# A change to a kernel

A Trainium2 kernel in raw Bass. Each change is traced through the code before it is run; then its result is given, and at the end why.

## The inputs

From the reference program:

~~~python
D_MODEL = 1024
BATCH = 1
SEQ = 512
DEPTH = 2
D_BRANCH = 512
M_HEADS = 4
M_HEAD_DIM = D_BRANCH // M_HEADS
M_CHUNK = 64
M_CONV = 4
R_BLOCKS = 8
R_BLOCK_DIM = D_BRANCH // R_BLOCKS
R_CONV = 4
R_C = 8.0
A_HEADS = 8
A_HEAD_DIM = D_BRANCH // A_HEADS
IDX_HEADS = 8
IDX_DIM = 64
TOPK_MAX = 256
Q_BLOCK = 128
ROPE_THETA = 10000.0
D_FF = 3 * D_MODEL
FFN_CONV = 3
EPS = 1e-6
IN_SPLITS = (
    2 * D_BRANCH,
    D_BRANCH,
    D_BRANCH,
    M_HEADS,
    M_HEADS,
    D_BRANCH,
    D_BRANCH,
    D_BRANCH,
    D_BRANCH,
    D_BRANCH,
    IDX_HEADS * IDX_DIM,
    IDX_DIM,
    IDX_HEADS,
    3 * D_MODEL,
)
N_IN = sum(IN_SPLITS)
CHUNK = 64
D_RWKV = D_MODEL // 2
HEAD_SIZE = 64
N_HEADS = D_RWKV // HEAD_SIZE
D_DECAY_LORA = max(32, int(round(1.8 * D_MODEL ** 0.5 / 32)) * 32)
D_AAA_LORA = max(32, int(round(1.8 * D_MODEL ** 0.5 / 32)) * 32)
D_MV_LORA = max(32, int(round(0.7 * D_MODEL ** 0.5 / 32)) * 32)
D_POOL = D_MODEL // 2
N_MOD = 6 * D_MODEL
def setup_inputs(seed=0):
    out = dict(first_inputs(seed))
    for name, value in second_inputs(seed + 1).items():
        if name != "x":
            out[name + "_2"] = value
    return out
def setup_inputs(seed=0):
    import zlib
    import numpy as np
    out = dict(_drawn_inputs(seed))
    spreads = {}
    factors = {'mlstm_conv_b': 5.5,
     'mlstm_i_bias': 64.0,
     'mlstm_norm': 5.305,
     'rglru_b_a': 44.713,
     'rglru_b_x': 23.775,
     'ffn_conv_b': 3.239,
     'norm_final': 2.729,
     'v_down_2': 2.987,
     'mu_v_2': 7.021,
     'w_up_2': 8.0,
     'a0_2': 8.0,
     'v0_2': 64.0,
     'v_up_2': 2.956,
     'k_k_2': 15.22,
     'k_a_2': 4.192,
     'lnx_g_2': 10.987,
     'lnx_b_2': 60.595,
     'pool_scale_2': 9.388,
     'norm_ffn': 4.118,
     'norm2_g_2': 3.491}
    for name, (base, spread) in spreads.items():
        noise = np.random.default_rng([zlib.crc32(name.encode()), seed]).standard_normal(out[name].shape)
        drawn = base * np.exp(spread * noise) if base else spread * noise
        out[name] = __import__('jax').numpy.asarray(drawn.astype(out[name].dtype))
    for name, factor in factors.items():
        out[name] = (out[name] * factor).astype(out[name].dtype)
    return out
~~~

## The kernel

This version passes the check below. Parts that the changes do not touch are left out, as marked.

~~~python
import math
from collections import namedtuple
from contextlib import ExitStack, contextmanager
import numpy as np
import concourse.bass as bass
from concourse import mybir
FP32 = mybir.dt.float32
FP32R = mybir.dt.float32r
ALU = mybir.AluOpType
ACT = mybir.ActivationFunctionType
AX = mybir.AxisListType
P = 128
D = 1024
S = 512
# ... lines 15 to 31 left out
CH = 64
NCH = S // CH
# ... lines 34 to 38 left out
def constants():
    p = np.arange(P)[:, None]
    c = np.arange(P)[None, :]
    q = p % CH
    f = np.arange(CH)[None, :]
# ... lines 44 to 48 left out
    cols["blockones"] = (p // CH == c // CH)
# ... lines 50 to 71 left out
class Core:
    MOST = 156
    LASTING = ("ring_", "down_")
    def __init__(self, nc, ctx):
        self.nc, self.ctx = nc, ctx
        self.sems, self.used, self.idle, self.made = {}, [], {}, 0
    def sb(self, name, shape, dt=FP32):
        return self.ctx.enter_context(self.nc.sbuf_tensor(name, shape, dt))
    def sem(self, name):
# ... lines 81 to 85 left out
        if name not in self.used and not name.startswith(self.LASTING):
            self.used.append(name)
        return self.sems[name]
    @contextmanager
    def stage(self):
        with self.nc.Block() as block:
            yield block
        nums = sorted(self.sems[name].num for name in self.used)
        first = [n for n in nums if n - 1 not in nums]
        last = [n for n in nums if n + 1 not in nums]
        for a, b in zip(first, last):
            self.nc.gpsimd.sem_clear(range(a, b + 1))
        for name in self.used:
            self.idle[name] = self.sems.pop(name)
        self.used = []
# ... lines 101 to 105 left out
NormSems = namedtuple("NormSems", "x squared pair summed mean root rstd spread normed hi lo")
class Ring:
    def __init__(self, core):
        self.core = core
# ... lines 110 to 119 left out
    def load(self, sp, u, parts):
        for s in (0, 1):
            if not (isinstance(u, int) and u == 0):
                sp.wait_ge(self.split[s], u)
            for n, (dst, src) in enumerate(parts[s]):
                sp.dma_start(dst, src).then_inc(self.extra[s] if n else self.loaded[s], 16)
    def round(self, act, u, s, view, n_extra):
# ... lines 127 to 131 left out
        self.core.nc.scalar.activation(view(self.hi[:, s]), view(self.raw[:, s]), ACT.Copy)\
# ... lines 133 to 138 left out
class Section:
    def __init__(self, name, pairs, src, view=None, dmas=(1, 1)):
        self.name, self.pairs, self.src, self.dmas = name, pairs, src, dmas
        self.view = view or ((lambda b: b), (lambda b: b))
class Schedule:
# ... lines 144 to 155 left out
    def load_pair(self, sp, sec, i):
        self.ring.load(sp, self.u0[sec.name] + i, [sec.src(i, s) for s in (0, 1)])
# ... lines 158 to 174 left out
    def load(self, sp, names, more=True):
        at = [s.name for s in self.sections].index(names[0])
        secs = self.sections[at:at + len(names)]
        after = self.sections[at + len(names):at + len(names) + 1] if more else []
        for n, sec in enumerate(secs):
# ... lines 180 to 183 left out
            elif sec.pairs > 2:
# ... lines 185 to 193 left out
class Kernel:
    SQ, NTMP, RSTD, ROWS = 17, 12, 14, 27
# ... lines 196 to 204 left out
        self.core = core = Core(nc, ctx)
# ... lines 206 to 212 left out
        self.arena = core.sb("arena", [P, 52, S])
# ... lines 214 to 216 left out
        self.ps = ctx.enter_context(nc.psum_tensor("banks", [P, 8, S], FP32))
# ... lines 218 to 227 left out
    def col(self, name, j=0):
# ... lines 229 to 237 left out
        nc, core, ps = self.nc, self.core, self.ps
# ... lines 239 to 305 left out
    def norm_sems(self, tag):
        sem = self.core.sem
        return NormSems(sem(tag + "x_added"), sem(tag + "squared"), sem(tag + "pair_added"), sem(tag + "summed"),
                        sem(tag + "mean"), sem(tag + "root"), sem(tag + "rstd"), sem(tag + "spread"),
                        sem(tag + "normed"), sem(tag + "act_hi"), sem(tag + "act_lo"))
    def sq(self, i):
        return self.arena[:, self.SQ + i % 4, :]
    def square_act(self, act, n, i, m, pairs=True):
        if i >= 4:
            if not pairs:
                act.wait_ge(n.summed, i - 3)
            elif i % 2:
# ... lines 318 to 321 left out
        self.nc.scalar.activation(self.sq(i), self.x[:, m, :], ACT.Square).then_inc(n.squared, 1)
    def pair_dve(self, dve, n, j):
        dve.wait_ge(n.squared, 2 * j + 2)
        self.nc.vector.tensor_tensor(self.sq(2 * j), self.sq(2 * j), self.sq(2 * j + 1), ALU.add)\
            .then_inc(n.pair, 1)
    def sum_columns(self, pe, n, i, cols, first, last):
# ... lines 328 to 330 left out
        for t in range(ST):
            ins = self.nc.tensor.matmul(self.ps[:, 4 + t, 0:w], self.sq(i)[:, t * P:t * P + P], cols,
# ... lines 333 to 342 left out
    def spread_pe(self, pe, n, rstd, bank, wait=True):
# ... lines 344 to 351 left out
    def root_act(self, act, n, j=0):
        act.wait_ge(n.mean, j + 1)
        self.nc.scalar.activation(self.token_cols(j), self.token_cols(j), ACT.Sqrt).then_inc(n.root, 1)
    def rstd_dve(self, dve, n):
# ... lines 356 to 358 left out
        dve.wait_ge(n.root, 1)
        self.nc.vector.reciprocal(r, r).then_inc(n.rstd, 1)
    def normalise_act(self, act, n, shift=None):
        for k in range(KD):
            act.wait_ge(n.normed, k + 1)
            src = self.arena[:, self.NTMP + k % 2, :]
            if shift is None:
                i = self.nc.scalar.activation(self.hi[:, k, :], src, ACT.Copy)
            else:
                i = self.nc.scalar.activation(self.hi[:, k, :], src, ACT.Identity, bias=shift(k))
# ... lines 369 to 408 left out
    def tiles(self, a, n):
        return self.arena[:, a:a + n, :]
# ... lines 411 to 413 left out
    def tiles(self, a, n):
        return self.arena[:, a:a + n, :]
# ... lines 416 to 418 left out
    def merge(self, srcs, gate, acc_at, prod_at, out, first_bank=None, last_gates=None):
        nc, core, ring, ps, A = self.nc, self.core, self.ring, self.ps, self.arena
# ... lines 421 to 425 left out
        merged, used = sem("merged"), sem("branch_bank_free")
# ... lines 427 to 429 left out
        def act_part(act):
            for b in range(n_br):
                if b == 2:
                    act.wait_ge(ring.done[1], u + 1)
                dst = self.hi[:, 4 * (b % 2):4 * (b % 2) + 4, :]
                if b or not first_made:
                    nc.scalar.activation(dst, self.tiles(srcs[b], 4), ACT.Copy).then_inc(y_hi, 1)
# ... lines 437 to 445 left out
        def pe_part(pe):
            for b in range(n_br):
# ... lines 448 to 451 left out
                for s in (0, 1):
# ... lines 453 to 455 left out
                    for t in range(4):
                        m = 4 * s + t
                        if b:
                            pe.wait_ge(used, 8 * (b - 1) + m + 1)
                        elif first_made:
# ... lines 461 to 471 left out
        def dve_part(dve):
            def lo_of(b):
                dve.wait_ge(y_hi, b + 1 - first_made)
                hl = slice(4 * (b % 2), 4 * (b % 2) + 4)
                nc.vector.tensor_tensor(self.lo[:, hl, :], self.tiles(srcs[b], 4),
# ... lines 477 to 480 left out
            for b in range(n_br):
                for m in range(KD):
# ... lines 483 to 490 left out
                    if b == 0:
                        nc.vector.tensor_tensor(acc[:, m, :], ps[:, m, :], g, ALU.mult).then_inc(used, 1)
                    else:
                        nc.vector.tensor_tensor(prod[m % 2], ps[:, m, :], g, ALU.mult).then_inc(used, 1)
# ... lines 495 to 506 left out
        def bank_ready(pe, m):
            pe.wait_ge(used, 8 * (n_br - 1) + m + 1)
        def first_done(eng):
            eng.wait_ge(used, KD)
        return MergeParts(pe_part, act_part, dve_part, bank_ready, first_done)
class Outer:
# ... lines 513 to 530 left out
    def hi(self, act, i, s):
        self.k.nc.scalar.activation(self.k.hi[:, self.at(i, s), :], self.source(i, s), ACT.Copy).then_inc(self.hi_ok, 1)
# ... lines 533 to 537 left out
    def slot_pe(self, pe, i, s, first):
# ... lines 539 to 544 left out
        for kk in range(width):
            op = self.base + 2 * s + kk
            for m in range(KD):
# ... lines 548 to 554 left out
                elif kk == width - 1 and m == KD - 1:
                    ins.then_inc(ring.done[s], 1)
    def last_pe(self, pe, between):
# ... lines 558 to 562 left out
        for n, m in enumerate(self.order):
            cols = slice(m * P, m * P + P)
            for kk in (0, 1):
# ... lines 566 to 570 left out
                elif n == KD - 1 and kk == 1:
                    ins.then_inc(ring.done[s], 1)
                elif kk == 1:
# ... lines 574 to 576 left out
        last = self.pairs - 1
# ... lines 578 to 673 left out
    def norm_twice(self, nxt):
        k, n, last_u = self.k, self.n, self.u0 + self.pairs
        ps, nc = k.ps, k.nc
# ... lines 677 to 700 left out
        def dve_part(dve):
# ... lines 702 to 711 left out
            dve.wait_ge(n.root, 1)
# ... lines 713 to 719 left out
            dve.wait_ge(n.root, 2)
# ... lines 721 to 733 left out
class First(Kernel):
# ... lines 735 to 737 left out
    MQ, MK, MO, RX, RG, MV, GATES, HID = 28, 32, 36, 40, 44, 48, 28, 28
# ... lines 739 to 808 left out
    def top_rounds(self, dve, qt, r0, r1):
        A, w, best = self.arena, (qt + 1) * P, self.small[:, 0:8]
        total = A[:, self.SC + qt, 0:w]
        left = A[:, self.SC, 2 * P:2 * P + w] if qt == 1 else A[:, self.AV + 2, 0:w]
        for r in range(r0, r1):
            src = total if r == 0 else left
            self.nc.vector.max(best, src)
            dve.drain()
            self.nc.vector.match_replace(left, best, src, TAKEN)
# ... lines 818 to 820 left out
    def branch_inputs(self, n, rope_dram, small_dram, before, after=None, raw=None):
        nc, core, ring, ps, A = self.nc, self.core, self.ring, self.ps, self.arena
# ... lines 823 to 848 left out
        rows_ok, aw_t = sem("gate_rows"), sem("index_weights_t")
# ... lines 850 to 961 left out
        turn_bank = [4, 5, 6, 5]
        def turn_pe(pe, h):
# ... lines 964 to 966 left out
            elif h == 3:
                pe.wait_ge(yt_used, 2)
            for tt in range(ST):
                last = nc.tensor.transpose(ps[:, turn_bank[h], tt * P:tt * P + P], num[:, h * ST + tt, :],
# ... lines 971 to 975 left out
        def late_turns_dve(dve):
            for h in (3, 2):
                dve.wait_ge(yt, h + 1)
                ts_(A[:, self.YA + h, :], ps[:, turn_bank[h], :], self.col("mlstm_norm", h), None, ALU.mult)\
# ... lines 980 to 1036 left out
        def rope_act(act, i, u_, b):
            self.wait_tile(act, u_, b)
            act.wait_ge(turn_used, i)
            for q in range(4):
                ins = nc.scalar.activation(turned[b % 2][32 * q:32 * q + 32, :],
                                           ps[32 * swapped(q):32 * swapped(q) + 32, b, :], ACT.Copy)
# ... lines 1043 to 1052 left out
        def pad_act(act, i, u_, b):
# ... lines 1054 to 1056 left out
            nc.scalar.activation(pad[b % 2][:, 3:3 + S], ps[:, b, :], ACT.Copy).then_inc(ring.bank_free[b], 1)
# ... lines 1058 to 1085 left out
        def act_part(act):
# ... lines 1087 to 1089 left out
            for q in range(4):
                ins = nc.scalar.activation(turned[1][32 * q:32 * q + 32, :],
                                           ps[32 * swapped(q):32 * swapped(q) + 32, 1, :], ACT.Copy)
            ins.then_inc(turn_ok, 1)
            act.wait_ge(ring.done[1], um + 1)
            nc.scalar.activation(R0, ps[32:36, 3, :], ACT.Copy)
            nc.scalar.activation(R1, ps[0:4, 3, :], ACT.Copy)
            nc.scalar.activation(aw_rows, ps[64:72, 3, :], ACT.Copy)
# ... lines 1098 to 1136 left out
            for b in range(4):
                self.wait_tile(act, u["mv"], 3)
                nc.scalar.activation(A[:, self.MV + b, :], ps[:, b, :], ACT.Copy).then_inc(ring.bank_free[b], 1)
# ... lines 1140 to 1183 left out
            for h in (0, 1):
# ... lines 1185 to 1189 left out
                nc.scalar.activation(A[:, self.YA + h, :], ps[:, turn_bank[h], :], ACT.Copy,
                                     scale=self.col("mlstm_norm", h)).then_inc(yt_used, 1)
            for b in range(4):
                self.wait_tile(act, u["av"], 3)
                nc.scalar.activation(A[:, self.AV + b, :], ps[:, b, :], ACT.Copy).then_inc(ring.bank_free[b], 1)
        tt_, ts_, stt_ = nc.vector.tensor_tensor, nc.vector.tensor_scalar, nc.vector.scalar_tensor_tensor
        def rope_dve(dve, i, dst, b):
            dve.wait_ge(turn_ok, i)
            tt_(dst, ps[:, b, :], cos, ALU.mult).then_inc(ring.bank_free[b], 1)
            tt_(turned[b % 2], turned[b % 2], sin, ALU.mult)
            dve.drain()
            tt_(dst, dst, turned[b % 2], ALU.add).then_inc(turn_used, 1)
# ... lines 1202 to 1241 left out
        def conv_dve(dve, i, b, w, j, dst, taps, jw):
            dve.wait_ge(pad_ok, i)
            src = pad[b % 2]
            ts_(dst, src[:, 0:S], self.col(w + "_w", jw), self.col(w + "_b", j), ALU.mult, ALU.add)
            for t in range(1, taps):
                dve.drain()
                ins = stt_(dst, src[:, t:t + S], self.col(w + "_w", jw + t * self.conv_tiles[w]), dst,
# ... lines 1249 to 1457 left out
    def gates_attention(self):
        nc, core, ring, ps, A = self.nc, self.core, self.ring, self.ps, self.arena
# ... lines 1460 to 1475 left out
        def gate_steps(pe, first, count):
            for q in range(first, first + count):
# ... lines 1478 to 1488 left out
                elif i == 5 and b == 3 and k in (1, 3):
# ... lines 1490 to 1519 left out
        def att_pe(pe, n0):
            qt = order[n0]
            for h in range(A_HEADS):
# ... lines 1523 to 1528 left out
                elif n0:
# ... lines 1530 to 1557 left out
        def att_act(act, n0):
            qt = order[n0]
            n = (qt + 1) * P
            for h in range(A_HEADS):
# ... lines 1562 to 1568 left out
                nc.scalar.activation(prob_t[c % 2][:, 0:n], ps[:, 5, 0:n], ACT.Copy).then_inc(pt_ok, 1)
# ... lines 1570 to 1574 left out
            def sigmoid():
                act.wait_ge(gate_out, b)
                gates = self.tiles(self.GATES + a, b - a)
# ... lines 1578 to 1582 left out
            if n0 == 3:
                act.wait_ge(heads_used, 2)
                act.wait_ge(heads_left, 2)
                for s in (0, 1):
                    act.wait_ge(spent, s + 1)
                    nc.scalar.activation(self.hi[:, 2 * s:2 * s + 2, :], self.tiles(self.YA + 2 * s, 2), ACT.Copy)\
# ... lines 1589 to 1608 left out
        def att_dve(dve, n0):
# ... lines 1610 to 1635 left out
            if n0 == 3:
                for s in (0, 1):
                    dve.wait_ge(half_hi, s + 1)
                    nc.vector.tensor_tensor(self.lo[:, 2 * s:2 * s + 2, :], self.tiles(self.YA + 2 * s, 2),
# ... lines 1640 to 1663 left out
    def ffn_up(self, n, ada, mod_at, params, down):
        adav = ada.rearrange("(k p) n -> p k n", p=P)
        ada_w, acc, sums = self.tiles(0, KD), self.arena[:, 20, :], 8
# ... lines 1667 to 1669 left out
        nc, core, ring, ps, A = self.nc, self.core, self.ring, self.ps, self.arena
# ... lines 1671 to 1694 left out
        def act_part(act):
            act.wait_ge(pad_zero, 1)
            def turn(i):
                act.wait_ge(ada_used, i + 1)
                act.dma_start(ada_w, adav[:, :, bass.ds(i * 512, 512)]).then_inc(ada_in, 16)
                for t in (0, 1):
                    self.wait_tile(act, i + u, t)
                    nc.scalar.activation(pad[t][:, 3:3 + S], ps[:, t, :], ACT.Copy)\
# ... lines 1703 to 1716 left out
        def dve_part(dve):
# ... lines 1718 to 1732 left out
            def condition(i):
                dve.wait_ge(ada_in, i * 16 + 16)
                nc.vector.tensor_scalar(acc, ada_w[:, 0, :], c_act[:, 0:1], None, ALU.mult)
                for k in range(1, KD):
                    dst = acc if k < KD - 1 else \
                        A[:, bass.ds(i + sums, 1), :].rearrange("p a n -> p (a n)")
                    dve.drain()
                    ins = nc.vector.scalar_tensor_tensor(dst, ada_w[:, k, :], c_act[:, k:k + 1], acc,
                                                         ALU.mult, ALU.add)
                ins.then_inc(ada_used, 1)
            def product(i, t):
                dve.wait_ge(gelu_ok, i * 2 + (t + 1))
                self.wait_tile(dve, i + u, 2 + t)
                dst = A[:, bass.ds(i * 2 + (self.HID + t), 1), :].rearrange("p a n -> p (a n)")
                nc.vector.tensor_tensor(dst, ps[:, 2 + t, :], g[t], ALU.mult).then_inc(ring.bank_free[2 + t], 1)
# ... lines 1748 to 1766 left out
        def bank_ready(pe, m):
            if m < 4:
                pe.wait_ge(ring.bank_free[m], u + LAST + 1)
            elif m == 4:
                pe.wait_ge(mod_ok, 1)
            elif m == 5:
# ... lines 1773 to 1775 left out
    def front(self, nxt, ada, mod_at):
        A = self.arena
        out = Outer(self, "o_", "w_out", 2, lambda i, s: self.tiles(8 + 4 * i + 2 * s, 2), base=4)
        def first_bank(pe, m):
            if m == 5:
                pe.wait_ge(self.core.sem("y_t_used"), 4)
            elif m == 6:
# ... lines 1783 to 1824 left out
        inputs = nxt.branch_inputs(down.n, rope_scratch, small_dram, lambda sp: sp.wait_ge(down.lo_ok, down.slots))
        return joined(Parts(lambda sp: nxt.load_first(sp, "misc"), *norm[1:]), inputs)
    def back_scan(self, nxt, pool_w, lora_w, v_first):
        down = self.down
        down.settle()
        x_final = self.core.sem("x_final")
        norm, final_x = down.norm_twice(nxt)
        return joined(Parts(lambda sp: nxt.load_first(sp, "lora"), *norm[1:]),
                      nxt.inputs(down.n, pool_w, lora_w, lambda sp: sp.wait_ge(x_final, 1), final_x),
                      nxt.prepare(v_first), nxt.scan())
class Second(Kernel):
    R, K, V, B, KK, G, GG, YB = 0, 4, 8, 12, 16, 20, 24, 28
# ... lines 1837 to 1843 stand in the diff
        self.l = l
        part = lambda at, n: self.small[:, at:at + n]
        self.mod, self.mod_all = part(64 + 48 * l, 48), part(192 + 48 * l, 48)
        self.gs1, self.gs2 = (part(176, 8), part(288, 8)) if l else (part(160, 8), part(168, 8))
        self.sum_cols = part(192, 16).rearrange("p (m c) -> p m c", c=2)
    def gain1(self, k):
        return self.gs1[:, k:k + 1]
    def shift1(self, k):
        return self.mod[:, k:k + 1]
    def gain2(self, k):
        return self.gs2[:, k:k + 1]
# ... lines 1855 to 1909 left out
    def inputs(self, n, pool_w, lora_w, x_final, final_x=None):
        nc, core, ring, ps, A = self.nc, self.core, self.ring, self.ps, self.arena
# ... lines 1912 to 1915 left out
        tmp = [A[:, self.TMP, :], A[:, self.TMP + 1, :]]
# ... lines 1917 to 1925 left out
        def shift_act(act, n, u_, b):
            self.wait_tile(act, u_, b)
            act.wait_ge(shift_ok, n)
            nc.scalar.activation(pad[b % 2][:, W:W + S], ps[:, b, :], ACT.Copy).then_inc(ring.bank_free[b], 1)
            act.drain().then_inc(pad_ok, 1)
        def shift_dve(dve, n, b, mu, dst):
# ... lines 1932 to 1936 left out
            nc.vector.scalar_tensor_tensor(dst, tmp[b % 2], mu, z, ALU.mult, ALU.add).then_inc(shift_ok, 1)
        def pool_out(act, g):
            act.wait_ge(pool_prod, g + 1)
            nc.scalar.activation(A[:, self.YB + g, :], ps[:, 4 + g, :], ACT.Copy,
                                 scale=self.col("pool_scale", g)).then_inc(pool_read, 1)
        u_l = u["lora"]
        def sp_part(sp):
# ... lines 1944 to 1956 left out
            sp.dma_start(self.kept_pool, self.tiles(self.YB, 4)).then_inc(pool_kept, 16)
# ... lines 1958 to 1984 left out
        def pool_step(act, g):
# ... lines 1986 to 1989 left out
            nc.scalar.activation(pad[0][:, W:W + S], ps[:, g, :], ACT.Copy).then_inc(ring.bank_free[g], 1)
# ... lines 1991 to 1993 left out
        def rkv_act(act, i):
            for b in range(4):
                self.wait_tile(act, i + u["rkv"], b)
                act.wait_ge(shift_ok, i * 4 + (b + 4))
                nc.scalar.activation(pad[b % 2][:, W:W + S], ps[:, b, :], ACT.Copy)\
# ... lines 1999 to 2024 left out
        def pool_dve(dve, g):
# ... lines 2026 to 2028 left out
            src, bufs = pad[0], [pad[1], wide]
            for step in range(g + 1):
                dst = bufs[step % 2]
                nc.vector.tensor_tensor(dst[:, W:W + S], src[:, W:W + S],
                                        src[:, W - 2 ** step:W - 2 ** step + S], ALU.add)
                dve.drain()
                src = dst
            ic = self.c("inv_count")[:, 16 * g:16 * g + 16]
            nc.vector.tensor_tensor(out[:, 0:16], src[:, W:W + 16], ic, ALU.mult)
            dve.drain()
            nc.vector.tensor_tensor(out[:, 0:16], out[:, 0:16], pad[0][:, W:W + 16], ALU.subtract)
            nc.vector.scalar_tensor_tensor(out[:, 16:S], src[:, W + 16:W + S], 1.0 / 2 ** (g + 1),
                                           pad[0][:, W + 16:W + S], ALU.mult, ALU.subtract)
            dve.drain().then_inc(pooled_ok, 1)
        def rkv_dve(dve, i):
            for b in range(4):
                at = i * 4 + (self.R + b)
                dst = A[:, at, :] if isinstance(i, int) else A[:, bass.ds(at, 1), :].rearrange("p a n -> p (a n)")
                at = i * 4 + (mu_row + b)
                mu = self.cols[:, mu_buf, at:at + 1] if isinstance(i, int) else self.cols[:, mu_buf, bass.ds(at, 1)]
                shift_dve(dve, i * 4 + (b + 8), b, mu, dst)
                if b % 2:
                    self.schedule.lo(dve, i + (u["rkv"] + 1), b // 2)
        def dve_part(dve):
# ... lines 2053 to 2058 left out
            nc.vector.memset(reset.rearrange("p (c t) -> p c t", t=CH)[:, :, 0:1], 0.0)
# ... lines 2060 to 2074 left out
    def prepare(self, v_first):
        nc, core, ring, ps, A = self.nc, self.core, self.ring, self.ps, self.arena
        u = self.u0["gates_b"]
        sem = core.sem
        w_in_s, act0, x_kept, pool_kept = sem("lora_w_in"), sem("lora_act"), sem("x_kept"), sem("pool_kept")
        shift_ok = sem("shift_ok")
        vf_in, lora_ps, dec, aa, gg, vv = (sem("v_first_in"), sem("lora_ps"), sem("decay_sig"), sem("a_sig"),
                                           sem("g_out"), sem("v_sig"))
        sq_ok, ss, root, rk_ok, bonus, bv_ok = (sem("key_sq"), sem("key_ss"), sem("key_root"), sem("rk"),
                                                sem("bonus"), sem("bonus_used"))
        cum, exps, lora_v, used = sem("cum"), sem("exps"), sem("lora_v"), sem("column_used")
        t_ok, t_used = sem("tm_turned"), sem("tm_used")
        WUA, GU0, GUV = (A[:, self.LW + j, :] for j in range(3))
        L0, L1, L2 = (A[:, self.LORA + j, :] for j in range(3))
        T = [A[:, self.TMP + j, :] for j in range(4)]
        reset = A[:, self.RESET, :]
# ... lines 2091 to 2096 stand in the diff
            if self.l == 0:
                sp.wait_ge(shift_ok, 17)
                sp.dma_start(v_first, self.tiles(self.V, 4)).then_inc(vf_in, 16)
            else:
                sp.dma_start(self.tiles(self.VF, 4), v_first).then_inc(vf_in, 16)
            self.load(sp, ["gates_b", "gates_a"])
            sp.wait_ge(vf_in, 16)
        def gate_pe(pe, q):
            i, b = divmod(q, 4)
            s, t = divmod(b, 2)
            if t == 0:
                pe.wait_ge(ring.split[s], u + i + 1)
            pe.wait_ge(ring.bank_free[b], u + i)
            wh, wl = (v[:, s].rearrange("p (k n) -> p k n", k=KD)[:, :, t * P:t * P + P] for v in (ring.hi, ring.lo))
            for k in range(KD):
                last = three_pass(nc, ps[:, b, :], (wh[:, k], wl[:, k]), (self.hi[:, k, :], self.lo[:, k, :]),
                                  k == 0, k == KD - 1)
            last.then_inc(ring.done[s] if t else ring.tile[s], 1)
        def pe_part(pe):
# ... lines 2116 to 2121 stand in the diff
                if j:
                    pe.wait_ge(root, j)
                    pe.wait_ge(bv_ok, j)
                    pe.wait_ge(gg, j)
                nc.tensor.matmul(ps[:, 4, :], WUA[0:64, c], L0[0:64, :], start=True, stop=True)
                nc.tensor.matmul(ps[:, 5, :], WUA[64:128, c], L0[64:128, :], start=True, stop=True)
                nc.tensor.matmul(ps[:, 6, :], GU0[:, c], L1, start=True, stop=False)
                nc.tensor.matmul(ps[:, 6, :], GUV[0:32, c], L2[0:32, :], start=False, stop=True).then_inc(lora_ps, 1)
                if self.l:
                    if j:
# ... lines 2132 to 2149 stand in the diff
                    for pr in range(NP):
                        for h in (0, 1):
# ... lines 2152 to 2158 stand in the diff
            i, b = divmod(q, 4)
            self.wait_tile(act, u + i, b)
            if q == 0:
                act.wait_ge(x_kept, 16)
            if q == 8:
                act.wait_ge(pool_kept, 16)
            nc.scalar.activation(self.gate_tile(q), ps[:, b, :], ACT.Sigmoid).then_inc(ring.bank_free[b], 1)
        def act_part(act):
            for j in range(4):
                act.wait_ge(lora_ps, j + 1)
                if j:
                    act.wait_ge(used, j)
                nc.scalar.activation(T[0], ps[:, 4, :], ACT.Sigmoid, bias=self.col("w0", j)).then_inc(dec, 1)
                nc.scalar.activation(A[:, self.B + j, :], ps[:, 5, :], ACT.Sigmoid, bias=self.col("a0", j))\
                    .then_inc(aa, 1)
                if self.l:
                    act.wait_ge(lora_v, j + 1)
# ... lines 2176 to 2183 stand in the diff
                nc.scalar.activation(T[2], ps[:, 4, :], ACT.Sqrt).then_inc(root, 1)
                act.wait_ge(cum, j + 1)
# ... lines 2186 to 2199 stand in the diff
        def dve_part(dve):
            ts_, tt_, stt_ = nc.vector.tensor_scalar, nc.vector.tensor_tensor, nc.vector.scalar_tensor_tensor
            dve.drain()
            if self.l:
                dve.wait_ge(vf_in, 16)
            for j in range(4):
                r, kx, v, b, kk, g, vf = (A[:, x + j, :] for x in (self.R, self.K, self.V, self.B, self.KK,
                                                                   self.G, self.VF))
                ts_(kk, kx, self.col("k_k", j), None, ALU.mult)
                dve.drain()
                tt_(T[2], kk, kk, ALU.mult).then_inc(sq_ok, 1)
# ... lines 2211 to 2214 left out
                if self.l:
                    tt_(X0, vf, v, ALU.subtract)
                    dve.drain()
                    dve.wait_ge(vv, j + 1)
# ... lines 2219 to 2221 left out
                dve.drain().then_inc(cum, 1)
# ... lines 2223 to 2230 left out
                dve.wait_ge(root, j + 1)
# ... lines 2232 to 2239 left out
                tt_(A[:, self.BV + j, :], ps[:, 5, :], v, ALU.mult).then_inc(bv_ok, 1)
                dve.wait_ge(exps, j + 1)
                dve.drain()
                tt_(r, r, T[0], ALU.mult)
                k3, e3 = (y.rearrange("p (c t) -> p c t", t=CH) for y in (kk, T[0]))
                tt_(k3[:, :, 1:CH], k3[:, :, 1:CH], e3[:, :, 0:CH - 1], ALU.mult)
                tt_(kx, kx, T[1], ALU.mult)
                tt_(b, b, T[1], ALU.mult)
                nc.vector.tensor_copy(egl[:, 8 * j:8 * j + 8].unsqueeze(2), e3[:, :, CH - 1:CH])
                dve.drain().then_inc(used, 1)
# ... lines 2250 to 2257 left out
    def scan(self):
        nc, core, ps, A = self.nc, self.core, self.ps, self.arena
# ... lines 2260 to 2272 left out
        wide = lambda m: m.unsqueeze(1).to_broadcast([P, 8, CH])
        as3 = lambda v: v.rearrange("p (u n) -> p u n", n=CH)
        LEVELS = (2, 4, 8, 16, 32)
        units = [(cc, pr, h) for cc in (0, 1) for pr in range(NP) for h in (0, 1)]
        pairs = [(pr, h) for pr in range(NP) for h in (0, 1)]
        cols = lambda cc, pr: slice((cc * NP + pr) * CH, (cc * NP + pr) * CH + CH)
        LAST = len(LEVELS) - 1
        def y_pairs(g, cc, pr):
            tok = slice((2 * g + cc) * CH, (2 * g + cc) * CH + CH)
            for h in (0, 1):
                q, col, o, yb = self.halves(h), cols(cc, pr), slice(pr * CH, pr * CH + CH), 3 + cc
                nc.tensor.matmul(ps[q, yb, o], A[q, self.R + pr, tok], state[cc][q, o], start=True, stop=False)
                nc.tensor.matmul(ps[q, yb, o], PKT[q, col], A[q, self.V_TM + g, col], start=False, stop=False)
                last = nc.tensor.matmul(ps[q, yb, o], PBT[q, col], U[cc][q, o], start=False, stop=True)
            return last
        def pe_part(pe):
            def products(g, bank, part=units):
                for cc, pr, h in part:
                    q, col = self.halves(h), (cc * NP + pr) * CH
                    tok = slice((2 * g + cc) * CH, (2 * g + cc) * CH + CH)
                    r, k, b, kk = (A[q, x + pr, tok] for x in (self.R, self.K, self.B, self.KK))
                    lhs, rhs_ = ((b, kk), (kk, b), (k, kk), (k, r), (b, r))[bank]
                    last = nc.tensor.matmul(ps[q, bank, col:col + CH], lhs, rhs_, start=True, stop=True)
# ... lines 2296 to 2302 left out
            for g in range(4):
                for n, lv in enumerate(LEVELS):
                    for cc in (0, 1):
# ... lines 2306 to 2314 left out
                        for pr, h in pairs:
                            q, col, o = self.halves(h), cols(cc, pr), slice(pr * CH, pr * CH + CH)
# ... lines 2317 to 2319 left out
                    for cc in (0, 1):
                        pe.wait_ge(w_ok, 10 * g + 2 * n + cc + 1)
                        for pr, h in pairs:
                            q, col, o = self.halves(h), cols(cc, pr), slice(pr * CH, pr * CH + CH)
                            ot = slice(256 + pr * CH, 256 + pr * CH + CH)
# ... lines 2325 to 2332 left out
                for cc in (0, 1):
                    c = 2 * g + cc
                    tok = slice(c * CH, c * CH + CH)
                    pe.wait_ge(s_ok, c + 1)
                    for pr, h in pairs:
                        q, col, o = self.halves(h), cols(cc, pr), slice(pr * CH, pr * CH + CH)
                        nc.tensor.matmul(ps[q, 5, o], A[q, self.KK + pr, tok], state[cc][q, o],
                                         start=True, stop=False)
                        last = nc.tensor.matmul(ps[q, 5, o], AKT[q, col], A[q, self.V_TM + g, col],
# ... lines 2342 to 2345 left out
                    elif g < 3:
                        products(g + 1, 0)
                    pe.wait_ge(r_ok, c + 1)
                    for pr, h in pairs:
                        q, o = self.halves(h), slice(pr * CH, pr * CH + CH)
                        last = nc.tensor.matmul(ps[q, 6, o], XX[cc][q, 256 + pr * CH:256 + pr * CH + CH],
# ... lines 2352 to 2357 left out
                    elif g < 3:
                        products(g + 1, 1).then_inc(prod, 1)
                    pe.wait_ge(u_ok, c + 1)
                    for pr, h in pairs:
                        q, col, o = self.halves(h), cols(cc, pr), slice(pr * CH, pr * CH + CH)
                        nc.tensor.matmul(ps[q, 7, o], A[q, self.KB_TM + g, col], A[q, self.V_TM + g, col],
                                         start=True, stop=False)
                        last = nc.tensor.matmul(ps[q, 7, o], A[q, self.BB_TM + g, col], U[cc][q, o],
                                                start=False, stop=True)
                    last.then_inc(s_ps, 1)
                    for pr in range(NP if cc else 2):
                        last = y_pairs(g, cc, pr)
                    if cc:
                        last.then_inc(y_ps, 1)
        def act_part(act):
            for g in range(4):
                for cc in (0, 1):
                    c = 2 * g + cc
                    act.wait_ge(y_ps, c + 1)
                    nc.scalar.activation(A[:, self.KB_TM + g, cc * 256:cc * 256 + 256], ps[:, 3 + cc, 0:256],
                                         ACT.Copy).then_inc(y_used, 1)
        def dve_part(dve):
            tt_, stt_ = nc.vector.tensor_tensor, nc.vector.scalar_tensor_tensor
            half = lambda v, cc: v.rearrange("p (c n) -> p c n", c=2)[:, cc, :]
            level1 = self.c("level1").unsqueeze(1).to_broadcast([P, NP, CH])
            level1t = self.c("levelT1").unsqueeze(1).to_broadcast([P, NP, CH])
# ... lines 2384 to 2393 left out
            def outer_mask(g, n):
                if n == 0:
                    tt_(as3(AKT), as3(ps[:, 2, :]), wide(self.c("upper")), ALU.mult)
                elif n == 2:
# ... lines 2398 to 2401 left out
                elif n == 4:
# ... lines 2403 to 2412 left out
            for g in range(4):
                for n, lv in enumerate(LEVELS):
                    level = self.c(f"level{lv}").unsqueeze(1).to_broadcast([P, NP, CH])
# ... lines 2416 to 2424 left out
                for cc in (0, 1):
# ... lines 2426 to 2441 left out
                    dve.drain()
                    tt_(as3(new), as3(new), egl[:, :, c:c + 1].to_broadcast([P, NP, CH]), ALU.mult)\
                        .then_inc(s_ok, 1)
                    if cc == 0 and g < 3:
                        first_level(0)
        return Parts(None, pe_part, act_part, dve_part)
    def mixed(self):
        nc, core, ring, ps, A = self.nc, self.core, self.ring, self.ps, self.arena
        u = self.u0["gates_a"] + 1
        sem = core.sem
        cent, sq_ok, var_ok, root, y_ok, yt, y_out = (sem("centred"), sem("sq_tm"), sem("var"), sem("std"),
# ... lines 2453 to 2459 stand in the diff
        def sp_part(sp):
            sp.wait_ge(keys_read, NCH)
            sp.wait_ge(sem("pool_kept"), 16)
            sp.dma_start(self.tiles(self.KK, 4), self.kept_pool).then_inc(pool_in, 16)
        def pe_part(pe):
            pe.wait_ge(y_read, NCH)
            self.pe_feature(pe, u, spent)
            pe.wait_ge(y_ok, 1)
            for pr in range(NP):
                for c in range(NCH):
                    for h in (0, 1):
                        q = self.halves(h)
                        col = ((c % 2) * NP + pr) * CH
                        last = nc.tensor.matmul(ps[q, 4 + pr, c * CH:c * CH + CH],
                                                A[q, self.KB_TM + c // 2, col:col + CH],
                                                self.c("ident")[q, q], start=True, stop=True)
                last.then_inc(yt, 1)
        def gate_act(act, b):
            self.wait_tile(act, u, b)
            nc.scalar.activation(self.gate_tile(12 + b), ps[:, b, :], ACT.Sigmoid).then_inc(ring.bank_free[b], 1)
        def act_part(act):
            act.wait_ge(cent, 1)
            nc.scalar.activation(sq, y, ACT.Square).then_inc(sq_ok, 1)
            gate_act(act, 0)
            act.wait_ge(var_ok, 1)
            nc.scalar.activation(stat, stat, ACT.Sqrt).then_inc(root, 1)
            gate_act(act, 1)
            self.schedule.hi(act, u + 1, 0)
            gate_act(act, 2)
            act.wait_ge(pool_in, 16)
            for s in (0, 1):
                act.wait_ge(spent, s + 1)
                nc.scalar.activation(self.hi[:, 2 * s:2 * s + 2, :], self.tiles(self.KK + 2 * s, 2), ACT.Copy)\
                    .then_inc(half_hi, 1)
            gate_act(act, 3)
            self.schedule.hi(act, u + 1, 1)
            for pr in range(NP):
                act.wait_ge(yt, pr + 1)
                nc.scalar.activation(A[:, self.R + pr, :], ps[:, 4 + pr, :], ACT.Identity,
                                     scale=self.col("lnx_g", pr), bias=self.col("lnx_b", pr)).then_inc(y_out, 1)
            act.wait_ge(sem("y_gated"), 1)
        def dve_part(dve):
# ... lines 2502 to 2505 left out
            ts_(stat, stat, -1.0 / CH, None, ALU.mult)
# ... lines 2507 to 2509 left out
            nc.vector.tensor_reduce(stat, sq, AX.X, ALU.add)
            dve.drain()
            ts_(stat, stat, 1.0 / CH, EPS_GN, ALU.mult, ALU.add).then_inc(var_ok, 1)
            dve.wait_ge(root, 1)
# ... lines 2514 to 2517 left out
            for s in (0, 1):
                dve.wait_ge(half_hi, s + 1)
                nc.vector.tensor_tensor(self.lo[:, 2 * s:2 * s + 2, :], self.tiles(self.KK + 2 * s, 2),
                                        self.hi[:, 2 * s:2 * s + 2, :].bitcast(FP32), ALU.subtract).then_inc(half_lo, 1)
            self.schedule.lo(dve, u + 1, 1)
            for pr in range(NP):
                dst = A[:, self.R + pr, :]
                dve.wait_ge(y_out, pr + 1)
                tt_(dst, dst, A[:, self.BV + pr, :], ALU.add)
                dve.drain()
                tt_(dst, dst, A[:, self.GG + pr, :], ALU.mult)
            dve.drain().then_inc(sem("y_gated"), 1)
        return Parts(sp_part, pe_part, act_part, dve_part)
    def gate_up(self, n, params, down):
        nc, core, ring, ps, A = self.nc, self.core, self.ring, self.ps, self.arena
        u = self.u0["gu"]
        silu_ok, used, spent = core.sem("silu_ok"), core.sem("silu_used"), core.sem("act_spent")
# ... lines 2535 to 2541 left out
        def act_part(act):
            def turn(i):
                for t in (0, 1):
                    self.wait_tile(act, i + u, t)
                    act.wait_ge(used, i * 2 + (t + 1))
# ... lines 2547 to 2556 left out
        def dve_part(dve):
            dve.sem_inc(used, 2)
            def product(i, t):
                self.wait_tile(dve, i + u, 2 + t)
                dve.wait_ge(silu_ok, i * 2 + (t + 1))
                dst = A[:, bass.ds(i * 2 + (self.HID + t), 1), :].rearrange("p a n -> p (a n)")
                nc.vector.tensor_tensor(dst, ps[:, 2 + t, :], g[t], ALU.mult).then_inc(used, 1)
# ... lines 2564 to 2578 left out
        def bank_ready(pe, m):
            if m < 4:
                pe.wait_ge(ring.bank_free[m], u + LAST + 1)
            elif m == 5 and params:
# ... lines 2583 to 2585 left out
    def output(self, down, out):
        nc, core, ps, A = self.nc, self.core, self.ps, self.arena
# ... lines 2588 to 2630 left out
        def act_part(act):
            down.act(act)
            for m in range(KD):
# ... lines 2634 to 2636 left out
                nc.scalar.activation(self.sq(m % 2), self.x[:, m, :], ACT.Square).then_inc(sq_ok, 1)
                nc.scalar.activation(self.x[:, m, :], self.x[:, m, :], ACT.Copy, scale=self.col("gain", m))\
# ... lines 2639 to 2642 left out
            for t in range(ST):
                nc.scalar.activation(y[:, t, 0:512], ps[:, t, :], ACT.Copy, scale=rstd[:, t:t + 1])\
                    .then_inc(left_ok, 1)
        def dve_part(dve):
            down.dve(dve)
            def total_of(m):
                dve.wait_ge(sq_ok, m + 1)
                if m == 0:
                    i = nc.vector.tensor_copy(total, self.sq(0))
                else:
                    dve.drain()
                    i = nc.vector.tensor_tensor(total, total, self.sq(m % 2), ALU.add)
# ... lines 2655 to 2671 left out
    def front(self, nxt, out_dram=None):
        out = Outer(self, "o_", "w_out", 2, lambda i, s: self.tiles(8 + 4 * i + 2 * s, 2),
# ... lines 2674 to 2681 left out
        def hidden(i, s):
            if isinstance(i, int) and i == 0:
                return self.tiles(self.HID + s, 1)
# ... lines 2685 to 2689 left out
        after = self.down.early() if nxt else self.output(self.down, out_dram)
# ... lines 2691 to 2807 left out
        core = f[0].core
# ... lines 2809 to 2818 left out
def opening(k, x_dram, pos_dram, c_dram, const_dram, rope_scratch, small_dram):
    nc, core, ps, A = k.nc, k.core, k.ps, k.arena
# ... lines 2821 to 2851 left out
    def raw_pe(pe, tiles, banks):
        pe.wait_ge(const_in, 16)
        for m, b in zip(tiles, banks):
# ... lines 2855 to 2857 left out
    def raw_act(act, tiles, banks):
        for m, b in zip(tiles, banks):
            act.wait_ge(raw_t, m + 1)
            nc.scalar.activation(k.x[:, m, :], ps[:, b, :], ACT.Copy).then_inc(n.x, 1)
    def raw_dve(dve, tiles, banks):
        for m, b in zip(tiles, banks):
# ... lines 2864 to 2895 left out
    def act_part(act):
# ... lines 2897 to 2919 left out
        for m in range(KD):
            act.wait_ge(x_t, m + 1)
            nc.scalar.activation(k.hi[:, m, :], ps[:, bank_of[m], :], ACT.Copy, scale=k.col("norm_mix", m))\
# ... lines 2923 to 3000 left out
~~~

## The check

Each version is built for the chip and then run in the instruction-level simulator with its race detector on. The run must end, and the outputs must be finite and agree with the reference within bounds. A version can fail by a data race, a semaphore race, a deadlock, NaN or inf, wrong values, a read of memory that it has not written, or a refusal by the build. The simulator fills memory that was never written with NaN and refuses most reads of bytes that still belong to an earlier tile.

## Change 1, to the kernel above

~~~diff
--- before.py
+++ after.py
@@ -1837,7 +1837,7 @@
     VF, BV = 32, 36
     LORA, RESET, LW, POOLW = 44, 47, 48, 51
     TMP = 40
-    KB_TM, V_TM, BB_TM = 32, 40, 44
+    KB_TM, V_TM, BB_TM = 40, 32, 44
     HID = 28
     def __init__(self, tag, other, l):
         super().__init__(tag, other)
@@ -2091,6 +2091,7 @@
         X0 = A[:, 51, :]
         egl = self.small[:, 0:32]
         EM = -math.exp(-0.5)
+        turn_bank = [6, 7, 4, 5]
         jobs = [(src, dst, g) for src, dst in ((self.V, self.V_TM), (self.K, self.KB_TM), (self.B, self.BB_TM))
                 for g in range(4)]
         def sp_part(sp):
@@ -2116,6 +2117,7 @@
             pe.wait_ge(w_in_s, 80)
             pe.wait_ge(act0, 1)
             pe.wait_ge(sem("pool_read"), 4)
+            gate_pe(pe, 0)
             pe.wait_ge(shift_ok, 17)
             for j in range(4):
                 c = slice(j * P, j * P + P)
@@ -2132,18 +2134,29 @@
                         pe.wait_ge(vv, j)
                     nc.tensor.matmul(ps[:, 7, :], GUV[32:64, c], L2[32:64, :], start=True, stop=True)\
                         .then_inc(lora_v, 1)
-                gate_pe(pe, 3 * j)
+                gate_pe(pe, 3 * j + 1)
                 pe.wait_ge(sq_ok, j + 1)
                 pe.wait_ge(dec, j + 1)
                 nc.tensor.matmul(ps[:, 4, :], self.c("blockones"), T[2], start=True, stop=True).then_inc(ss, 1)
-                gate_pe(pe, 3 * j + 1)
+                gate_pe(pe, 3 * j + 2)
                 pe.wait_ge(rk_ok, j + 1)
                 pe.wait_ge(aa, j + 1)
                 nc.tensor.matmul(ps[:, 5, :], self.c("blockones"), T[3], start=True, stop=True).then_inc(bonus, 1)
-                gate_pe(pe, 3 * j + 2)
-            pe.wait_ge(used, 4)
-            pe.wait_ge(exps, 4)
+                if j < 3:
+                    gate_pe(pe, 3 * j + 3)
+            pe.wait_ge(cum, 4)
             for n, (src, _, g) in enumerate(jobs):
+                if n == 0:
+                    pe.wait_ge(gg, 4)
+                elif n == 1 and self.l:
+                    pe.wait_ge(vv, 4)
+                elif n == 2:
+                    pe.wait_ge(root, 4)
+                elif n == 3:
+                    pe.wait_ge(bv_ok, 4)
+                elif n == 4:
+                    pe.wait_ge(used, 4)
+                    pe.wait_ge(exps, 4)
                 if n >= 4:
                     pe.wait_ge(t_used, n - 3)
                 for cc in (0, 1):
@@ -2152,7 +2165,7 @@
                             q = self.halves(h)
                             col = (cc * NP + pr) * CH
                             tok = (2 * g + cc) * CH
-                            last = nc.tensor.matmul(ps[q, 4 + n % 4, col:col + CH], A[q, src + pr, tok:tok + CH],
+                            last = nc.tensor.matmul(ps[q, turn_bank[n % 4], col:col + CH], A[q, src + pr, tok:tok + CH],
                                                     self.c("ident")[q, q], start=True, stop=True)
                 last.then_inc(t_ok, 1)
         def gate_act(act, q):
@@ -2176,8 +2189,7 @@
                     nc.scalar.activation(T[1], ps[:, 7, :], ACT.Sigmoid, bias=self.col("v0", j)).then_inc(vv, 1)
                 nc.scalar.activation(A[:, self.GG + j, :], ps[:, 6, :], ACT.Copy).then_inc(gg, 1)
                 if j:
-                    for q in range(3 * j - 3, 3 * j):
-                        gate_act(act, q)
+                    gate_act(act, 3 * j - 1)
                 if j == 1:
                     self.schedule.hi(act, u + 1, 1)
                 act.wait_ge(ss, j + 1)
@@ -2186,14 +2198,15 @@
                 nc.scalar.activation(T[0], A[:, self.G + j, :], ACT.Exp)
                 nc.scalar.activation(T[1], A[:, self.G + j, :], ACT.Exp, scale=-1.0)
                 act.drain().then_inc(exps, 1)
+                gate_act(act, 3 * j)
+                gate_act(act, 3 * j + 1)
                 if j < 3:
                     i, s = ((1, 0), (2, 0), (2, 1))[j]
                     self.schedule.hi(act, u + i, s)
-            for q in (9, 10, 11):
-                gate_act(act, q)
+            gate_act(act, 11)
             for n, (_, dst, g) in enumerate(jobs):
                 act.wait_ge(t_ok, n + 1)
-                nc.scalar.activation(A[:, dst + g, :], ps[:, 4 + n % 4, :], ACT.Copy,
+                nc.scalar.activation(A[:, dst + g, :], ps[:, turn_bank[n % 4], :], ACT.Copy,
                                      scale=-1.0 if dst == self.BB_TM else 1.0).then_inc(t_used, 1)
                 if n in (3, 7):
                     self.schedule.hi(act, u + 3, n // 4)
@@ -2453,7 +2466,7 @@
                                                       sem("y_tm"), sem("y_t"), sem("y_affine"))
         spent, half_hi, half_lo, pool_in = sem("gate_spent"), sem("branch_half_hi"), sem("branch_half_lo"), sem("pool_in")
         y = self.tiles(self.KB_TM, 4).rearrange("p g (u n) -> p (g u) n", n=CH)
-        sq = self.tiles(self.TMP, 4).rearrange("p g (u n) -> p (g u) n", n=CH)
+        sq = self.tiles(self.V_TM, 4).rearrange("p g (u n) -> p (g u) n", n=CH)
         stat = self.small[:, 32:64]
         wide = lambda v: v.unsqueeze(2).to_broadcast([P, 32, CH])
         y_read, keys_read = sem("scan_y_read"), sem("rhs_ps")
~~~

### Trace

1. Hunks in order.
 - `KB_TM, V_TM` become 40 and 32: the time-major K now lies over `TMP` (40..43), the time-major V over `VF` (32..35).
 - New `turn_bank = [6, 7, 4, 5]`.
 - PE: `gate_pe(pe, 0)` is moved ahead of `shift_ok, 17`; the other gates run one place earlier in the j loop.
 - PE before the turns: `used, 4` and `exps, 4` give way to `cum, 4`, then per-job waits on gg, vv, root, bv_ok, and used/exps at n=4.
 - Turn matmul and ACT copy use `turn_bank[n % 4]`.
 - ACT: the `gate_act` calls are redistributed.
 - `mixed`: `sq` goes from `TMP` to `V_TM`.

2. Does ACT still run all twelve gates in order? j=0 runs 0, 1. j=1 runs 2 after gg, then 3, 4. j=2 runs 5, then 6, 7. j=3 runs 8, then 9, 10. The tail runs 11. PE runs 0, then 1, 2, 3 in j=0; 4, 5, 6; 7, 8, 9; and 10, 11 in j=3, since `if j < 3` guards the last call. Each gate appears once on each side.

3. Can the early gate 0 hang? It needs `ring.split[0]` at u+1 and `bank_free[0]` at u. `rkv_dve` calls `self.schedule.lo(dve, i + (u["rkv"] + 1), b // 2)`, which for the last of the three rkv pairs is the first gate pair, before the prepare part of the DVE. `Schedule.load` takes `after`, the section following, so the first gate pair is fetched ahead of prepare's own load. `bank_free[0]` comes from `rkv_act`. Nothing here needs later PE work, and `act0` has already been waited for.

4. j=0 by hand. PE: gate 0, lora matmuls, gate 1, ss, gate 2, bonus, gate 3. ACT: lora_ps 1, dec, aa, gg, ss 1, root, cum 1, exps, then gates 0 and 1, both finished by PE before ss 1. `gate_act(0)` now asks for `x_kept, 16` in j=0 rather than j=1; that DMA belongs to the input phase, whose issuing lines are left out. The visible SP code of prepare comes after it and holds no wait on ACT. The hi round of (u+1, slot 0) needs gates 0 and 1, which are done.

5. Middle trip, j=1. PE waits root 1, bv_ok 1, gg 1, then gate 4 needs `split[0]` at u+2 and `bank_free[0]` at u+1. ACT gives both at the end of its j=0, apart from the DVE's lo; the DVE lines holding that lo are left out. Its needed inputs, hi from ACT j=0, do not depend on PE j=1. Gate 5 needs `bank_free[1]`, from ACT j=0.

 Gate 6 is now before the lora matmuls of j=2: it needs `bank_free[2]` from `gate_act(2)`, ahead of ACT's ss 2 wait, and the split of (u+1, 1), whose hi comes right after `gate_act(2)` under `if j == 1`. That hi needs gate 3, which PE issued in j=0. A matching lo anywhere in DVE's j=1 needs at most bonus 2 and exps 2, both available ahead of gate 6.

6. j=2 and j=3. Gate 7 takes `bank_free[3]` from `gate_act(3)` (end of ACT j=1); gate 8 takes `gate_act(4)` and the round (u+2, 0), which needs gate 5. Gate 9 takes `gate_act(5)`, reached after gg 3 and before ss 3. Gates 10 and 11 take `gate_act(6)` and `gate_act(7)` from the end of ACT j=2, and the round (u+2, 1), which needs gate 7. `gate_act(8)` keeps `pool_kept, 16`. No cycle shows.

7. Is V ready when it is turned after `cum, 4`? For l=1 the subtraction `tt_(X0, vf, v, ALU.subtract)` and the `vv` wait precede `dve.drain().then_inc(cum, 1)`; the three lines between are left out, but they are the only place for the blend that `BV` uses later. After cum, the visible use `tt_(A[:, self.BV + j, :], ps[:, 5, :], v, ...)` only reads v, so overlap with the PE read is harmless. For l=0, shift_ok 17 covers V.

8. Does copying V into 32..35 destroy `VF`? ACT writes after t_ok 1, PE issues that turn after cum 4, and each `vf` read lies before its cum drain. The chain VF read, cum, turn, t_ok, write is closed. In l=0 VF is not loaded.

9. Does K's copy into 40..43 hit T? The DVE still reads `T[0]` and `T[1]` until `dve.drain().then_inc(used, 1)`. Job 4 waits `used, 4` and `exps, 4`, and ACT writes tile 40 only after t_ok 5. `T[2]` and `T[3]` were read by PE matmuls earlier in its stream; the Trainium skill states that matmuls start and complete in program order. K and B are final at used 4 too, so jobs 4 to 11 read finished values.

10. Banks for jobs 0 to 3.
 - Bank 6: last read by the ACT copy that raises gg 4.
 - Bank 7: read by the v sigmoid, vv 4, when l=1; when l=0 its last printed reader is `pool_out`, covered by `pool_read, 4`.
 - Bank 4: the Sqrt raising root 4; dec 4 was waited before ss.
 - Bank 5: the DVE product raising bv_ok 4; aa was waited before bonus.

 Jobs 4 to 11 wait `t_used` n-3, the copy of the same bank four jobs earlier. The Trainium skill makes two engines on one bank and quadrant an error; each pair here is ordered by a semaphore. The ACT copy uses the same index expression.

11. Can these waits hang? gg, vv, root and exps are raised by ACT before its first `t_ok` wait; bv_ok and used need bonus 4 and exps 4, already issued or raised. `gate_act(11)` precedes the copies, and PE gate 11 precedes the turns.

12. Scan entry: the last jobs now leave bank 4 at copy 11 and bank 5 at copy 12 instead of 9 and 10. `products` writes bank 4. The opening waits of the scan are left out; a wait for all twelve copies would cover any order, a partial count would not. This cannot be decided from the printed lines.

13. Scan and mixed. Both regions hold the same two live tensors, exchanged. ACT writes y over one half of `KB_TM + g` after each y_ps, and the state matmuls reading that half stand before it on PE. In `mixed`, y is at 40..43 and sq at 32..35; left at `TMP`, sq would have landed on y, and the hunk avoids that. V_TM's scan reads precede the y reads, as before. `gate_tile` for 12 to 15 is left out; both old regions were live at `gate_act(act, 0)`, so it could not have used tile 32 or 40 there.

14. Weighing: no certain fault is met. The riskiest new access is ACT writing K over `TMP`, closed by `pe.wait_ge(used, 4)` and `exps, 4` at n=4. The unseen scan entry wait leaves some chance of a bank race. The forecast is a pass.

Verdict before the run: it passes the check (chance of passing: 80 in 100).

### Result

The version passed the check. It also gave the right result on a Trainium2 chip.

## Why change 1 passed

A near version failed with a data race:

~~~text
RaceCondition: Single-core race (core 0)
WRITE(arena) without proper synchronization with prior op READ(arena) which is DVE instruction #2008, but this WRITE is only synchronized with DVE instructions through #2002.
Prior Instruction I-18440 : DVE TensorTensor out=[dt.float32@arena_set+1536:[[26624, 128], [1, 512]]] in=[dt.float32@arena_set+1536:[[26624, 128], [1, 512]], dt.float32@arena_set+20480:[[26624, 128], [1, 512]]] op=AluOpType.mult 
Current Instruction I-17781 : ACT Activation wait:S[gate_rows]>=1 out=[dt.float32@arena_set+20480:[[26624, 128], [1, 512]]] in=[dt.float32@banks_set+3072:[[4096, 128], [1, 512]], 0, 1, 0] func=ActivationFunctionType.Copy  update:S[index_weights_t]++1
~~~

From that version to this one:

~~~diff
--- before.py
+++ after.py
@@ -1838,5 +1838,5 @@
     LORA, RESET, LW, POOLW = 44, 47, 48, 51
     TMP = 40
-    KB_TM, V_TM, BB_TM = 32, 40, 44
+    KB_TM, V_TM, BB_TM = 40, 32, 44
     HID = 28
     def __init__(self, tag, other, l):
@@ -2467,5 +2467,5 @@
         spent, half_hi, half_lo, pool_in = sem("gate_spent"), sem("branch_half_hi"), sem("branch_half_lo"), sem("pool_in")
         y = self.tiles(self.KB_TM, 4).rearrange("p g (u n) -> p (g u) n", n=CH)
-        sq = self.tiles(self.TMP, 4).rearrange("p g (u n) -> p (g u) n", n=CH)
+        sq = self.tiles(self.V_TM, 4).rearrange("p g (u n) -> p (g u) n", n=CH)
         stat = self.small[:, 32:64]
         wide = lambda v: v.unsqueeze(2).to_broadcast([P, 32, CH])
~~~

The place most easily broken is the early start of the turns. PE now begins job 0 after `pe.wait_ge(cum, 4)`, while DVE, after cum, still runs `tt_(r, r, T[0], ALU.mult)` and its neighbours on T[1], ending in `dve.drain().then_inc(used, 1)`. A copy of V into `TMP` would run beside those reads.

The near version had `V_TM` at 40, the tile of T[0]. Its message shows this pair: offset 20480 is 40 × 512, the prior DVE multiply works in place on offset 1536, tile 3 (R+3), and reads tile 40. The ACT copy reads offset 3072, bank 6, which is `turn_bank[0]`. It waits for the first count only. The names gate_rows and index_weights_t are likely t_ok and t_used on reused semaphores.

With `KB_TM, V_TM, BB_TM = 40, 32, 44`, V goes over VF, whose printed read precedes cum. K goes over T from job 4 on, behind `pe.wait_ge(used, 4)` and `pe.wait_ge(exps, 4)`. In `mixed`, y moves to 40 with `KB_TM`, so `sq` moves to `V_TM`; left at `TMP` it would land on y (not run).

The rule, an overwrite must be ordered after the earlier read, comes from the message.

The trace in hindsight. The forecast was right. Step 9 decided it: T[0] and T[1] are read until `used`, and tile 40 is written only after t_ok 5; step 8 gave the matching reason for V over VF. Step 7 rested on three left-out lines for the blend of V; it overstated in calling them the only place, since more lines are left out between cum and the `BV` product. Step 8 rested on those lines after cum holding no VF read, step 4 on the left-out DMA that raises x_kept, and step 5 on the left-out place of DVE's lo. Step 12 left the scan entry open for banks 4 and 5. The simulator pass settles these for the simulated run, and the correct chip result shows no harm there.

To carry over. When copies are let start at an earlier semaphore, check for each destination tile which engine still reads its old contents after that semaphore, and that the destinations written first are those whose last read precedes it. When a region constant moves, check the later users of the old region, as with `sq` and y here.
